# A change to a kernel

A Trainium2 kernel in raw Bass. Each change is traced through the code before it is run; then its result is given, and at the end why.

## The inputs

From the reference program:

~~~python
D_MODEL = 1024
BATCH = 1
SEQ = 128
DEPTH = 2
DEC_BATCH = 1
DEC_SEQ = 256
PAST_LEN = 128
GRID_W = 64
N_ATTN_LAYERS = (DEPTH + 1) // 2
N_FOURIER_LAYERS = DEPTH // 2
HEAD_DIM = 64
ATTN_WIDTH = D_MODEL // 2
N_HEADS = ATTN_WIDTH // HEAD_DIM
N_KV_HEADS = N_HEADS // 4
KV_GROUPS = N_HEADS // N_KV_HEADS
KV_WIDTH = N_KV_HEADS * HEAD_DIM
WINDOW = 128
Q_BLOCK = 128
POOL_WINDOWS = (2, 4, 8, 16)
POOL_GROUPS = len(POOL_WINDOWS)
POOL_WIDTH = D_MODEL // 2
POOL_GROUP_DIM = POOL_WIDTH // POOL_GROUPS
MIX_IN_A = ATTN_WIDTH + 2 * KV_WIDTH + POOL_WIDTH
MIX_OUT_A = ATTN_WIDTH + POOL_WIDTH
FOURIER_GROUPS = 4
FOURIER_WIDTH = D_MODEL
FOURIER_GROUP_DIM = FOURIER_WIDTH // FOURIER_GROUPS
N_EXPERT_GROUPS = 4
EXPERTS_PER_GROUP = 4
N_EXPERTS = N_EXPERT_GROUPS * EXPERTS_PER_GROUP
TOP_K = 2
D_EXPERT = D_MODEL // 2
ROPE_THETA = 10000.0
EPS = 1e-6
NEG = -1e30
kernel_name = "hybrid_dit_window_pool_fourier_hmoe_step"
~~~

The reference program's inputs, by name, type and shape:

~~~text
x_prompt: float32 [1, 128, 1024]
x_sample: float32 [1, 256, 1024]
cache_k: float32 [1, 1, 128, 2, 64]
cache_v: float32 [1, 1, 128, 2, 64]
c: float32 [1, 1024]
c_ctx: float32 [1024]
ada_w: float32 [2, 1024, 6144]
ada_b: float32 [2, 6144]
norm_mix: float32 [2, 1024]
norm_ffn: float32 [2, 1024]
a_w_in: float32 [1, 1024, 1280]
a_q_norm: float32 [1, 64]
a_k_norm: float32 [1, 64]
a_sink: float32 [1, 8]
pool_w: float32 [1, 4, 128, 128]
pool_scale: float32 [1, 512]
a_w_out: float32 [1, 1024, 1024]
f_w_in: float32 [1, 1024, 1024]
f_w_out: float32 [1, 1024, 1024]
router_g_w: float32 [2, 1024, 4]
router_g_b: float32 [2, 4]
router_e_w: float32 [2, 1024, 16]
router_e_b: float32 [2, 16]
moe_w1: float32 [2, 16, 1024, 512]
moe_w3: float32 [2, 16, 1024, 512]
moe_w2: float32 [2, 16, 512, 1024]
~~~

## The kernel

This version passes the check below. Parts that the changes do not touch are left out, as marked.

~~~python
from contextlib import ExitStack
import concourse.bass as bass
from concourse import mybir
import numpy as np
F32 = mybir.dt.float32
F32R = mybir.dt.float32r
BF16 = mybir.dt.bfloat16
I32 = mybir.dt.int32
ALU = mybir.AluOpType
ACT = mybir.ActivationFunctionType
AX = mybir.AxisListType
P = 128
D = 1024
KT = D // P
L = 2
SEQ = 128
DEC = 256
TOK = SEQ + DEC
NT = TOK // P
# ... lines 20 to 30 left out
NE = 16
NG = 4
EPG = 4
DE = 512
FC = DE // P
FG = 4
FD = D // FG
HALF = 512
BLK = 64
PAIRS = 2 * TOK
NPAIR = NE // 2
# ... lines 42 to 47 stand in the diff
GRID_W = 64
WINDOW = 128
LOWEST = -3.0e38
NS = 7
SLOT = KT * HALF
ADA_C = 6 * D // HALF
# ... lines 54 to 59 left out
def constant_columns():
# ... lines 61 to 67 left out
    rows = {
# ... lines 69 to 71 left out
        "limit": BLK * np.arange(1, NTHR + 1),
        "tri": (np.arange(NE)[None, :] < np.arange(NE)[:, None]).astype(float).ravel(),
        "jrow": np.arange(NOV),
        "first": BLK * np.arange(NE),
        "shift": BLK * NE - BLK - BLK * np.arange(NE),
# ... lines 77 to 80 left out
def attention_columns():
    out = {}
    tok = np.arange(DEC)
    half, nf = HD // 2, HD // 4
    freqs = (np.float32(10000.0) ** (-np.arange(nf, dtype=np.float32) / np.float32(nf))).astype(np.float32)
    cos, sin = np.zeros((DEC, HD)), np.zeros((DEC, HD))
    for n, pos in enumerate((tok // GRID_W, tok % GRID_W)):
# ... lines 88 to 147 left out
        self.last = {}
        self.of = {}
    def fill(self, key, who, bank=None, whole=True):
# ... lines 151 to 153 left out
        before = None
        if bank in self.last:
# ... lines 156 to 159 left out
        self.last[bank] = key
# ... lines 161 to 169 left out
    def add(self, key, who, bank=None):
# ... lines 171 to 176 left out
        self.last = {}
# ... lines 178 to 199 left out
        for hh in range(2):
# ... lines 201 to 288 left out
    def values(i, half, between=None):
# ... lines 290 to 345 left out
def build(nc, x_prompt, x_sample, cache_k, cache_v, ada_w,
# ... lines 347 to 376 left out
    with ctx:
# ... lines 378 to 392 left out
        x = sb("x", [P, NT, D])
        h = sb("h", [P, NT, D])
        T = sb("T", [P, KT, TOK])
        Z = sb("Z", [P, 7424])
        gate_b = sb("gate_b", [P, 2, D])
        special = sb("special", [P, max(N_ATT, N_FOUR)])
        cst = sb("cst", [P, N_CONST])
        before_bf, ones_bf = (sb(f"{k}_bf", [P, P], BF16)[:, :] for k in ("before", "ones"))
        Ms = sb("Ms", [P, NT + 1, NE], BF16)
        ada_row = sb("ada_row", [P, 2, HALF])
# ... lines 403 to 431 left out
        zeros = Z[:, at - P - HALF:at]
# ... lines 433 to 460 left out
        aT = zone(FC * 2 * BLK).rearrange("p (k s) -> p k s", k=FC)
# ... lines 462 to 465 left out
        zone(D - HIGH_SPLIT)
        S1 = special[:, 0:NT * QUAD].rearrange("p (t s) -> p t s", t=NT)
        assert at <= 7424
        h_low = sb_over("h_low", [P, NT, D], F32R, "h")
        high_in = NT * QUAD
        assert high_in + 2 * D + HIGH_SPLIT <= N_ATT
        h_high = [sb_over(f"h_high{t}", [P, D], F32R, "special", high_in + t * D) for t in range(2)]
        h_high.append(sb_over("h_high2", [P, HIGH_SPLIT], F32R, "special", high_in + 2 * D))
        h_high.append(sb_over("h_high3", [P, D - HIGH_SPLIT], F32R, "Z", high_at))
# ... lines 475 to 479 left out
        def high_pieces(t, hh):
            cuts = [HALF * hh, HALF * (hh + 1)]
# ... lines 482 to 486 left out
        scratch = special[:, 0:D]
# ... lines 488 to 520 left out
        ys = sb_over("ys", [P, 2, D], F32R, "T")
        Cs = sb_over("Cs", [P, 2, TOK], F32R, "T", 2 * D)
        wg = sb_over("wg", [P, D], F32, "T", D)
# ... lines 524 to 529 left out
            return special[:, a:a + w]
        def four(name):
            a, w = FOUR[name]
            return special[:, a:a + w]
        ident = con("ident")
        banks = [ctx.enter_context(nc.psum_tensor(f"bank{i}", [P, HALF], F32)) for i in range(8)]
# ... lines 536 to 542 stand in the diff
        params_in = sem("params_in")
        x_in = [sem(f"x_in{t}") for t in range(NT)]
        special_in = sem("special_in")
        full = sem("full")
        act_emptied = sem("act_emptied")
        dve_emptied = sem("dve_emptied")
# ... lines 549 to 578 left out
        steps = ("sel_ready",
# ... lines 580 to 589 left out
                 "comb_out",
                 "down_full",
                 "gated_out",
                 "down_high",
                 "down_out",
                 "back_full",
                 "back_out")
        pairs = [{k: sem(f"{k}_{l}") for k in steps} for l in range(L)]
        overs = [{k: sem(f"over_{k}_{l}") for k in steps + ("weights", "done")} for l in range(L)]
# ... lines 599 to 601 left out
                if 0 <= n - n_exp[l] < 3 * NE:
                    return l, (n - n_exp[l]) // 6, (n - n_exp[l]) % 6
        def late_count(n):
            return 16 * sum(expert_item(i) is not None for i in range(n % NS, n + 1, NS))
        def last_use(n, half=1):
            if expert_item(n):
# ... lines 608 to 614 stand in the diff
            for c, m in enumerate(N_WIN):
                if m == n:
                    return full, turn[("z", c, NT - 1)][1]
            for first, keys in ((N_WOUT, [("out", 0, c, NT - 1) for c in range(2)]),
                                (N_FIN, [("uT", 4 * c + 3) for c in range(2)]),
                                (N_FOUT, [("out", 1, c, NT - 1) for c in range(2)])):
# ... lines 621 to 636 left out
        def _(sp):
# ... lines 638 to 669 left out
            for n, src in enumerate(before0):
# ... lines 671 to 675 left out
            for l in range(L):
                n0, s, o = n_exp[l], pairs[l], overs[l]
                if l == 1:
                    for n, src in enumerate(before1):
                        weights(N_MIX1 + n, src)
                def expert(e, k, w):
                    n = n0 + k
                    for half, landed in enumerate((arrived, arrived_late)):
                        sp.wait_ge(*last_use(n - NS, half))
                        cs = slice(SLOT // 2 * half, SLOT // 2 * (half + 1))
                        sp.dma_start(ring[:, n % NS, cs], w[l, e, :, cs]).then_inc(landed[n % NS], 16)
                items = [(0, moe_w1), (1, moe_w1), (0, moe_w3), (1, moe_w3), (0, moe_w2), (1, moe_w2)]
                for p in range(NPAIR - 1):
                    for k, (u, w) in enumerate(items):
# ... lines 690 to 692 left out
                with sp.If(blocks > 0):
                    with sp.Fori(0, NOV) as j:
                        with sp.If(j < blocks):
                            sp.wait_ge(s["down_full"], 2 * (NPAIR - 1))
                            sp.wait_ge(o["done"], j + 1)
                            ex = sp.value_load(plan_i[0:1, bass.ds(j, 1)], min_val=0, max_val=NE - 1)
                            for m, w in enumerate((moe_w1, moe_w3, moe_w2)):
                                sp.dma_start(ring[:, m, :], w[l, bass.ds(ex, 1), :, :].rearrange("a p n -> p (a n)"))\
                                  .then_inc(o["weights"], 16)
                sp.wait_ge(o["done"], blocks + 1)
                p = NPAIR - 1
                for k, (u, w) in enumerate(items):
# ... lines 705 to 720 left out
        def _(act):
            act.dma_start(x[:, 0, :], x_prompt[0]).then_inc(x_in[0], 16)
            def emptied_inc(ins):
                ins.then_inc(act_emptied, 1)
            def rms(s, t):
# ... lines 726 to 731 left out
                act.activation(stat[:, 1, t:t + 1], stat[:, 0, t:t + 1], ACT.Sqrt, scale=1.0 / D, bias=con("eps"))\
                   .then_inc(rms_ready, 1)
            def ada_product(n):
# ... lines 735 to 737 left out
                emptied_inc(act.activation(ada_row[:, n % 2, :], b[:, :], ACT.Copy))
            def ada_read(n):
                l, cc = ADA[n]
                if cc in GATE_CHUNKS:
# ... lines 742 to 744 left out
                    for k in range(2):
                        b = stage_bank(("gate", n, k), act)
                        emptied_inc(act.activation(gate_b[:, k, HALF * (cc % 2):HALF * (cc % 2 + 1)], b[:, :], ACT.Copy))
# ... lines 748 to 784 left out
            def high_part(l, i):
                for hh in range(2):
                    key = ("tokens", l, i, hh)
                    act.wait_ge(full, turn[key][1])
                    for a, e in high_pieces(i, hh):
                        last = act.activation(high(i, a, e), banks[turn[key][0]][:, a - HALF * hh:e - HALF * hh], ACT.Copy)
# ... lines 791 to 799 left out
            def turned(i, half):
                w = SEQ if i == 0 else TOK
                for n in range(4 * half, 4 * half + 4):
# ... lines 803 to 805 left out
                    emptied_inc(act.activation(PT[:, n % 4, 0:w], b[:, 0:w], ACT.Copy))
            def z_copy(cc, i):
                if turn[("z", cc, i)][2] == "act":
                    b = stage_bank(("z", cc, i), act)
                    w, a = W_IN_COLS[cc], sum(W_IN_COLS[:cc])
                    emptied_inc(act.activation(z[:, i, a:a + w], b[:, 0:w], ACT.Copy))
# ... lines 812 to 832 left out
            for g in range(NPG + 1):
                if g < NPG:
# ... lines 835 to 837 left out
                    emptied_inc(act.activation(pooled[:, g % 2, :], b[:, 0:TOK], ACT.Copy))
# ... lines 839 to 847 left out
            emptied_inc(act.activation(kT, b[:, 0:TOK + PAST], ACT.Copy))
            for cc in range(NH // 2):
                b = stage_bank(("qT", cc), act)
                emptied_inc(act.activation(qT[:, cc, :], b[:, 0:TOK], ACT.Copy))
# ... lines 852 to 872 left out
            def moe(l):
                def silu(s, p):
                    act.wait_ge(s["up_full"], 2 * p + 1)
                    act.activation(sil, psA[:, :], ACT.Silu).then_inc(s["silu_out"], 1)
                def comb_copy(s, p, b, w):
                    act.wait_ge(s["comb_full"], p + 1)
                    for k, (a, e) in enumerate(((0, SEQ), (SEQ, TOK))):
                        act.activation(weighted_rows[0:w, a:e], psK[0][0:w, a:e], ACT.Copy, accum_out=row_weight[0:w, b, k:k + 1])
                    act.activation(Cs[0:w, b, :], psK[0][0:w, 0:TOK], ACT.Sign).then_inc(s["comb_out"], 1)
# ... lines 882 to 894 stand in the diff
                    hidden_cols(s, p)
                s, o = pairs[l], overs[l]
                for step in range(4):
                    act.wait_ge(s["gathered"], step + 1)
                    act.activation(xT[:, 0, 2 * step:2 * step + 2, :], psX[step % 2][:, :].rearrange("p (k s) -> p k s", k=2),
                                   ACT.Copy).then_inc(s["x_cols"], 1)
                for p in range(NPAIR - 1):
                    pair(s, p, p % 2)
                    down_high(s, p, 2 * BLK)
                act.wait_ge(plan_ready, l + 1)
                blocks = act.value_load(plan_i[0:1, NOV:NOV + 1], min_val=0, max_val=NOV)
                with act.If(blocks > 0):
                    with act.Fori(0, NOV) as j:
                        with act.If(j < blocks):
                            act.wait_ge(o["up_full"], 2 * j + 1)
                            act.activation(sil, psA[:, :], ACT.Silu).then_inc(o["silu_out"], 1)
                            comb_copy(o, j, 0, BLK)
# ... lines 912 to 918 stand in the diff
                    ada_product(20)
                    rms(2, 1)
                    affine(2, 0)
                    rms(2, 2)
                    ada_product(21)
# ... lines 924 to 927 left out
                    for g in range(FG):
                        b = stage_bank(("uT", 2 * g + 1), act)
                        emptied_inc(act.activation(uT[:, 2 * g + 1, :], b[:, 0:TOK], ACT.Copy))
                    for g in range(FG):
                        for i in range(NT):
                            if turn[("v", i, g)][2] == "act":
                                b = stage_bank(("v", i, g), act)
                                emptied_inc(act.activation(v[:, i, g, :], b[:, 0:VW], ACT.Copy))
                    middle = banks[turn["fM"][0]]
                    def middle_out(g):
                        act.wait_ge(dve_emptied, turn[("fT", 2 * g)][3])
                        return act.activation(T[0:1, 2 * g + 1, :], middle[32 * g:32 * g + 1, 0:TOK], ACT.Copy)\
                                  .then_inc(middle_out_done, 1)
                    for g in range(FG):
                        b = stage_bank(("fT", 2 * g + 1), act)
                        emptied_inc(act.activation(T[:, 2 * g + 1, :], b[:, 0:TOK], ACT.Copy))
# ... lines 944 to 966 left out
        def _(dve):
            def settle():
                dve.drain()
            def emptied_inc(ins):
                ins.then_inc(dve_emptied, 1)
            def bc(ap, *shape):
                return ap.to_broadcast([P, *shape])
            def norm(s, t):
# ... lines 975 to 977 left out
                dve.tensor_scalar(h[:, t, :], x[:, t, :], stat[:, 0, t:t + 1], None, ALU.mult).then_inc(normed, 1)
            def affine(s, t):
# ... lines 980 to 982 left out
                for k in range(4):
                    last = dve.tensor_scalar(T[:, 4 + k, t * P:(t + 1) * P], b[:, k * P:(k + 1) * P],
                                             mcol[:, l, f, 4 + k, 1, c:c + 1], mcol[:, l, f, 4 + k, 0, c:c + 1],
                                             ALU.mult, ALU.add)
                emptied_inc(last)
            def first_affine(j, t):
# ... lines 989 to 991 left out
                for k in (2 * j, 2 * j + 1):
                    last = dve.tensor_scalar(T[:, k, t * P:(t + 1) * P], banks[turn[key][0]][:, k % 4 * P:(k % 4 + 1) * P],
                                             mcol[:, 0, 0, k, 1, c:c + 1], mcol[:, 0, 0, k, 0, c:c + 1], ALU.mult, ALU.add)
# ... lines 995 to 998 left out
            def ada_read(n):
# ... lines 1000 to 1013 left out
                dve.scalar_tensor_tensor(m[:, :, 1, :], m[:, :, 1, :], 1.0, gain, ALU.add, ALU.mult).then_inc(affine_ready, 1)
# ... lines 1015 to 1018 left out
            def low_part(l, i):
                for hh in range(2):
                    dve.wait_ge(h_high_out, 2 * NT * l + 2 * i + hh + 1)
                    b = stage_bank(("tokens", l, i, hh), dve)
                    for a, e in high_pieces(i, hh):
                        last = dve.tensor_tensor(h_low[:, i, a:e], b[:, a - HALF * hh:e - HALF * hh], high(i, a, e), ALU.subtract)
                    emptied_inc(last)
            def gated_add(l):
                dve.wait_ge(act_emptied, turn[("gate", MIX_GATE[l] + 1, 1)][3])
                for hh in range(2):
                    for i in range(NT):
                        b = stage_bank(("out", l, hh, i), dve)
                        cs = slice(HALF * hh, HALF * (hh + 1))
                        n = NT * hh + i
                        gated = scratch[:, HALF * (n % 2):HALF * (n % 2 + 1)]
                        emptied_inc(dve.tensor_tensor(gated, b[:, :], gate_b[:, min(i, 1), cs], ALU.mult))
                        settle()
                        last = dve.tensor_tensor(x[:, i, cs], x[:, i, cs], gated, ALU.add)
# ... lines 1037 to 1054 left out
            def weighted(s, w):
                for t in range(NT):
                    dve.tensor_scalar(CT[:, t, 0:w], con("iota")[:, 0:w], G12[:, 1, t:t + 1], c12[:, 1, t:t + 1],
                                      ALU.is_equal, ALU.mult)
                settle()
                for t in range(NT):
                    last = dve.scalar_tensor_tensor(CT[:, t, 0:w], S1[:, t, 0:w], c12[:, 0, t:t + 1],
                                                    CT[:, t, 0:w], ALU.mult, ALU.add)
# ... lines 1063 to 1066 left out
            def slots_of_tokens():
                dve.tensor_tensor(MG, M12, bc(G.unsqueeze(1), 2, NT, NE), ALU.mult)
# ... lines 1069 to 1071 left out
            def route(l):
                b = stage_bank(("router", l), dve)
                parts = b[:, 0:TOK].rearrange("p (t q n) -> p t n q", t=NT, q=4)[:, :, 0:NG + NE, :]
                emptied_inc(dve.tensor_reduce(lg, parts, AX.X, ALU.add))
# ... lines 1076 to 1085 left out
                dve.tensor_tensor(dg, lgg, bc(mg.unsqueeze(2), NT, NG), ALU.subtract).then_inc(g_shifted, 1)
                dve.tensor_tensor(de, le, every(ml), ALU.subtract).then_inc(g_shifted, 1)
                settle()
                dve.scalar_tensor_tensor(sc4, dg, 0.0, bc(descending, NT, NG), ALU.is_equal, ALU.mult)
                dve.scalar_tensor_tensor(flat(sc16), flat(de), 0.0, by_expert, ALU.is_equal, ALU.mult)
# ... lines 1091 to 1097 left out
                dve.scalar_tensor_tensor(flat(le2), flat(o1), LOWEST, lg[:, :, NG:], ALU.mult, ALU.add)
# ... lines 1099 to 1103 left out
                dve.tensor_tensor(flat(sc16), flat(sc16), by_expert, ALU.mult)
                settle()
                dve.tensor_reduce(ml, sc16, AX.X, ALU.max)
                dve.tensor_tensor(M12[:, 0].rearrange("p t (g e) -> p t g e", g=NG), o1, every(og), ALU.mult)
# ... lines 1108 to 1110 left out
                dve.tensor_tensor(M12[:, 1].rearrange("p t (g e) -> p t g e", g=NG), o2, every(og), ALU.mult)
# ... lines 1112 to 1117 left out
                dve.tensor_scalar(ge, rank, float(BLK), float(BLK * NE), ALU.is_ge, ALU.mult)
# ... lines 1119 to 1125 left out
                one_hot(pairs[l], QUAD)
# ... lines 1127 to 1134 left out
                dve.tensor_tensor(tri_p, bc(ovc.unsqueeze(1), NE, NE),
                                  con("tri").rearrange("p (e f) -> p e f", e=NE), ALU.mult)
                settle()
                dve.tensor_tensor(ee, ee, every(se), ALU.mult)
# ... lines 1139 to 1141 left out
                dve.tensor_tensor(prod, M12, bc(ee.rearrange("p t g e -> p t (g e)").unsqueeze(1), 2, NT, NE), ALU.mult)
                dve.tensor_tensor(incl, ovb, ovc, ALU.add)
                dve.scalar_tensor_tensor(off, ovb, float(BLK), con("shift"), ALU.mult, ALU.add)
# ... lines 1145 to 1147 left out
                dve.tensor_scalar(off, off, -float(BLK * NE), 1.0 / (BLK * NE), ALU.add, ALU.mult)
                settle()
                dve.tensor_tensor(p1, c12[:, 0, :], c12[:, 1, :], ALU.add)
                dve.tensor_tensor(ge, ge, bc(off.unsqueeze(1), NT, NE), ALU.mult)
# ... lines 1152 to 1157 left out
                dve.tensor_tensor(p1, p1, pg, ALU.mult)
                dve.tensor_copy(plan_i[:, :], eidf).then_inc(plan_ready, 1)
                slots_of_tokens()
                dve.tensor_tensor(c12, c12, bc(p1.unsqueeze(1), 2, NT), ALU.mult)
                settle()
                weighted(pairs[l], QUAD)
            def moe(l):
                def gather_out(s, n):
                    dve.wait_ge(s["gathered"], n + 1)
                    q, step = n // 4, n % 4
                    dve.tensor_copy(xT[:, q % 2, 2 * step:2 * step + 2, :],
                                    psX[step % 2][:, :].rearrange("p (k s) -> p k s", k=2)).then_inc(s["x_cols"], 1)
                def hidden(s, p):
                    dve.wait_ge(s["silu_out"], p + 1)
                    dve.wait_ge(s["up_full"], 2 * p + 2)
                    dve.tensor_tensor(a_s, sil, psH[:, :], ALU.mult).then_inc(s["prod_out"], 1)
                def weights_and_gates(s, p, b, w):
                    dve.wait_ge(s["comb_out"], p + 1)
                    dve.tensor_scalar(wg[0:w, :], gate_b[0:w, 0, :], row_weight[0:w, b, 0:1], None, ALU.mult)
                    settle()
# ... lines 1178 to 1209 stand in the diff
                        down_parts(s, p - 1, 2 * BLK)
                    if half == 0 and q + 1 < NQUAD:
                        one_hot(s, QUAD)
                        settle()
                    if q + 1 < NQUAD:
# ... lines 1215 to 1220 left out
                    weights_and_gates(s, p, b, 2 * BLK)
# ... lines 1222 to 1224 left out
                s, o = pairs[l], overs[l]
                dve.sem_inc(o["done"], 1)
                dve.wait_ge(s["gathered"], 4)
                dve.wait_ge(act_emptied, turn[("gate", LAST_GATE[l] + 1, 1)][3])
                for p in range(NPAIR - 1):
                    pair(s, p, p % 2)
                down_parts(s, NPAIR - 2, 2 * BLK)
                dve.wait_ge(plan_ready, l + 1)
                blocks = dve.value_load(plan_i[0:1, NOV:NOV + 1], min_val=0, max_val=NOV)
                with dve.If(blocks > 0):
                    add_back(o, 0, 3 * psK)
                    with dve.Fori(0, NOV) as j:
                        with dve.If(j < blocks):
                            one_hot(o, BLK)
                            settle()
                            weighted(o, BLK)
                            dve.wait_ge(o["gathered"], j + 1)
                            dve.tensor_copy(xT[:, 0, :, 0:BLK], psX[0][:, :].rearrange("p (k s) -> p k s", k=KT))\
# ... lines 1243 to 1245 left out
                            dve.tensor_tensor(a_s, sil, psH[:, :], ALU.mult).then_inc(o["prod_out"], 1)
                            weights_and_gates(o, j, 0, BLK)
                            down_parts(o, j, BLK)
                            add_back(o, j + 1, 3 * psK)
                            dve.drain().then_inc(o["done"], 1)
# ... lines 1251 to 1267 stand in the diff
                        norm(2, i - 1)
            dve.memset(zeros, 0.0).then_inc(zeros_ready, 1)
            dve.wait_ge(small_in, loads[small_in])
            dve.tensor_copy(before_bf, con("before"))
            dve.tensor_copy(ones_bf, con("ones"))
# ... lines 1273 to 1277 left out
            for k, r in enumerate((R_CCTX, R_C)):
# ... lines 1279 to 1306 left out
            dve.tensor_tensor(zq, zq, bc(rq, NT, NQK, HD), ALU.mult)
            settle()
            for i in range(NT):
                dve.tensor_tensor(qk[:, i, 0:AW].rearrange("p (c k d) -> p k c d", k=NKV, d=HD),
                                  z[:, i, 0:AW].rearrange("p (k c d) -> p k c d", k=NKV, d=HD),
                                  bc(qk_gain[:, 0, :].unsqueeze(1).unsqueeze(1), NKV, NH // NKV, HD), ALU.mult)
            kz = zq[:, :, NH:NQK]
            dve.tensor_tensor(qk[:, :, AW:QKW].rearrange("p t (h d) -> p t h d", d=HD), kz,
                              bc(qk_gain[:, 1, :].unsqueeze(1).unsqueeze(1), NT, NKV, HD), ALU.mult)\
# ... lines 1316 to 1318 left out
            for i in (1, 2):
# ... lines 1320 to 1322 left out
                dve.tensor_tensor(r0, zi, bc(cosr, NQK, HD), ALU.mult)
# ... lines 1324 to 1326 left out
                for b2 in range(2):
                    sn = s5[:, :, b2, :].unsqueeze(1)
                    dve.tensor_tensor(r5[:, :, :, b2, :], z5[:, :, :, 1 - b2, :], bc(sn, NQK, 2, HD // 4), ALU.mult)
# ... lines 1330 to 1334 left out
            def scores(i, half):
                w = SEQ if i == 0 else TOK
                a, e = 4 * half, 4 * half + 4
                for n in range(a, e):
                    b = stage_bank(("score", i, n), dve)
                    out = heads(i, n, n + 1)[:, 0, :]
                    if i == 0:
                        emptied_inc(dve.tensor_scalar(out, b[:, 0:w], HD ** -0.5, None, ALU.mult))
                    else:
                        m = att("mask")[:, (i - 1) * TOK:i * TOK]
                        emptied_inc(dve.scalar_tensor_tensor(out, b[:, 0:w], HD ** -0.5, m, ALU.mult, ALU.add))
# ... lines 1346 to 1355 left out
                dve.tensor_scalar(nmx, mx, -1.0, None, ALU.mult)
                dve.tensor_tensor(es, sink[:, a:e], mx, ALU.subtract).then_inc(p_max, 1)
            def normalize(i, half):
# ... lines 1359 to 1365 left out
                for n in range(4):
                    pr = heads(i, 4 * half + n, 4 * half + n + 1)[:, 0, 0:w]
                    last = dve.tensor_scalar(pr, pr, den[:, n:n + 1], None, ALU.mult)
# ... lines 1369 to 1410 left out
            for g in range(FG):
                halves_apart("uT", g, uT, ALU.add, ALU.subtract)
# ... lines 1413 to 1417 left out
            for g in range(FG):
                halves_apart("fT", g, T, ALU.subtract, ALU.add)
# ... lines 1420 to 1423 left out
        def _(pe):
# ... lines 1425 to 1435 left out
            def ada_product(n):
# ... lines 1437 to 1444 left out
                for k in range(KT):
# ... lines 1446 to 1448 left out
                    last = pe.matmul(b[32 * q:32 * q + 32, :], cond[:, k, :], w[:, k, :],
                                     start=(k < 4), stop=(k >= 4 and not gate), skip_group_check=True)
                if gate:
                    for q in range(4):
                        r = (l * ADA_C + cc) * 4 + q
                        last = pe.matmul(b[32 * q:32 * q + 32, q * P:(q + 1) * P],
                                         ident[0:N_BROWS, r:r + 1].to_broadcast([N_BROWS, 32]), brows[:, :],
                                         start=False, stop=True, skip_group_check=True)
# ... lines 1457 to 1518 left out
            def route(l):
                pe.wait_ge(params_in, loads[params_in])
                logits = begin(("logits", l))
                for t in range(NT):
# ... lines 1523 to 1525 left out
                    for k in range(KT):
                        q = k % 4
                        cs = slice(t * P, (t + 1) * P)
                        last = pe.matmul(logits[32 * q:32 * q + 32, cs], router_w[:, l, k, :], T[:, k, cs],
                                         start=(k < 4), stop=(k >= 4), skip_group_check=True)
# ... lines 1531 to 1544 left out
                pe.matmul(b[:, 0:(NT + 1) * NE], before_bf, Ms.rearrange("p t e -> p (t e)"),
                          start=True, stop=False, skip_group_check=True)
                for t in range(NT):
                    later = NT - t
                    last = pe.matmul(b[:, (t + 1) * NE:(NT + 1) * NE], ones_bf,
                                     Ms[:, t, :].unsqueeze(1).to_broadcast([P, later, NE]),
                                     start=False, stop=(t == NT - 1), skip_group_check=True)
# ... lines 1552 to 1554 left out
            def moe(l):
                s, o = pairs[l], overs[l]
# ... lines 1557 to 1559 left out
                def first_gather():
                    for t in range(NT):
                        pe.wait_ge(s["sel_ready"], t + 1)
                        for part in range(2):
                            if (t, part) == (NT - 1, 1):
                                pe.wait_ge(dve_emptied, turn[("tokens", l, NT - 1, 1)][3])
                            for k in range(2):
                                rows_ = (high(t, k * P, (k + 1) * P), h_low[:, t, k * P:(k + 1) * P])[part]
                                last = pe.matmul(psX[0][:, k * QUAD:(k + 1) * QUAD], rows_, Sel[:, t, 0:QUAD],
                                                 start=(t + part + k == 0), stop=(t == NT - 1 and part == 1),
                                                 skip_group_check=True)
                    last.then_inc(s["gathered"], 1)
                def gather(s, out, k0, k1, w):
                    for k in range(k0, k1):
                        for t in range(NT):
                            for part in range(2):
                                rows_ = (high(t, k * P, (k + 1) * P), h_low[:, t, k * P:(k + 1) * P])[part]
                                last = pe.matmul(out[:, (k - k0) * w:(k - k0 + 1) * w], rows_, Sel[:, t, 0:w],
                                                 start=(t == 0 and part == 0), stop=(t == NT - 1 and part == 1))
                    last.then_inc(s["gathered"], 1)
                def gather_step(n):
# ... lines 1581 to 1585 left out
                    gather(s, psX[step % 2], 2 * step, 2 * step + 2, QUAD)
                def up_part(out, b, s0, ws, k0, k1):
                    for k in range(k0, k1):
                        for u, w in enumerate(ws):
                            last = pe.matmul(out[BLK * u:BLK * (u + 1), :], xT[:, b, k, s0 + BLK * u:s0 + BLK * (u + 1)],
                                             w[:, k, :], start=(k == 0), stop=(k == KT - 1), skip_group_check=True)
                    return last
                def middle(s):
                    for k in range(FC):
                        last = pe.transpose(psA[:, k * P:(k + 1) * P], a_s[:, k * P:(k + 1) * P], ident)
                    last.then_inc(s["mid_full"], 1)
                def combine_rows(s, s0, w):
# ... lines 1598 to 1614 stand in the diff
                    added = (p - 1) * (2 * NT)
                    def arrive(k, half):
                        for n in (n0 + 6 * p + k, n0 + 6 * p + k + 1):
                            if half:
                                pe.wait_ge(arrived_late[n % NS], late_count(n))
                            else:
# ... lines 1621 to 1634 left out
                    def backs(n0, n1):
                        for n in range(n0, n1):
                            if n == 0:
                                pe.wait_ge(s["down_out"], 2 * p)
                                pe.wait_ge(s["comb_out"], p + 1)
# ... lines 1640 to 1645 left out
                            if n == 5:
                                pe.wait_ge(s["back_out"], added + 1)
                            back(s, n, 1 - b, 2 * BLK, psB[n])
# ... lines 1649 to 1652 left out
                    s0 = 2 * BLK * half
                    up(psA, 0)
                    if half == 0:
                        pe.wait_ge(s["weighted"], q + 1)
                    if p >= 2:
                        pe.wait_ge(s["back_out"], added)
                    combine_rows(s, s0, 2 * BLK)
# ... lines 1660 to 1663 left out
                    up(psH, 2)
# ... lines 1665 to 1669 left out
                    middle(s)
                    if first:
                        gather_step(4 * (q + 1) + 2 * half + 1)
                    else:
                        backs(2, 2 * NT)
# ... lines 1675 to 1701 stand in the diff
                pe.wait_ge(act_emptied, marks[l]["act"])
                pe.wait_ge(dve_emptied, marks[l]["dve"])
                for p in range(NPAIR - 1):
                    pair(p)
                pe.wait_ge(plan_ready, l + 1)
                blocks = pe.value_load(plan_i[0:1, NOV:NOV + 1], min_val=0, max_val=NOV)
                with pe.If(blocks > 0):
                    pe.wait_ge(s["comb_out"], NPAIR - 1)
                    pe.wait_ge(s["down_out"], 2 * (NPAIR - 1))
                    pe.wait_ge(s["back_out"], (NPAIR - 2) * 2 * NT)
                    pe.wait_ge(s["act_cols"], NPAIR - 1)
                    for n in range(2 * NT):
                        if n >= 2:
                            pe.wait_ge(o["back_out"], n - 1)
                        back(o, n, 0, 2 * BLK, psK[n % 2])
                    with pe.Fori(0, NOV) as j:
                        with pe.If(j < blocks):
                            pe.wait_ge(o["sel_ready"], j * NT + NT)
                            gather(o, psX[0], 0, KT, BLK)
                            pe.wait_ge(o["x_cols"], j + 1)
                            pe.wait_ge(o["weights"], j * 48 + 48)
                            ow = [ring[:, m, :].rearrange("p (k n) -> p k n", k=KT) for m in range(3)]
                            up_part(psA, 0, 0, ow[0:1], 0, KT).then_inc(o["up_full"], 1)
                            up_part(psH, 0, 0, ow[1:2], 0, KT).then_inc(o["up_full"], 1)
                            pe.wait_ge(o["weighted"], j + 1)
                            pe.wait_ge(o["prod_out"], j + 1)
                            middle(o)
                            combine_rows(o, 0, BLK)
                            pe.wait_ge(o["act_cols"], j + 1)
                            for hh in range(2):
                                for k in range(FC):
                                    done = down(k, hh, ow[2:])
                                done.then_inc(o["down_full"], 1)
                            pe.wait_ge(o["comb_out"], j + 1)
                            pe.wait_ge(o["down_out"], 2 * j + 2)
                            for n in range(2 * NT):
                                pe.wait_ge(o["back_out"], j * (2 * NT) + (2 * NT + n - 1))
                                back(o, n, 0, BLK, psK[n % 2])
                pair(NPAIR - 1)
            pe.wait_ge(zeros_ready, 1)
            for _ in range(3):
                pe.matmul(banks[7][:, :], zeros[:, 0:P], zeros[:, P:P + HALF], start=True, stop=True)
# ... lines 1744 to 1750 left out
            for _ in range(2):
                pe.matmul(banks[7][:, 0:HALF // 2], zeros[:, 0:P], zeros[:, P:P + HALF // 2], start=True, stop=True)
# ... lines 1753 to 1773 left out
            def keep_warm(n, w=HALF):
# ... lines 1775 to 1778 left out
            keep_warm(1, HALF // 2)
# ... lines 1780 to 1816 left out
            for g in range(NPG):
                b = begin(("pool", g))
                cs = slice(U0 + g * P, U0 + (g + 1) * P)
                pe.matmul(b[:, 0:SEQ], z[:, 0, cs], att("band_ctx")[:, g * P:(g + 1) * P], start=True, stop=True)
                bl = att("band_lat").rearrange("p (g s t) -> p g s t", g=NPG, s=2)
                for q in range(2):
                    last = pe.matmul(b[:, SEQ:TOK], z[:, 1 + q, cs], bl[:, g, q, :], start=(q == 0), stop=(q == 1))
# ... lines 1824 to 1843 left out
            def scores(i, half):
                for n in range(4 * half, 4 * half + 4):
# ... lines 1846 to 1849 left out
                    rows_ = slice(HD * kv, HD * (kv + 1))
# ... lines 1851 to 1853 left out
            def values(i, half, between=None):
# ... lines 1855 to 1862 left out
                def products(n):
                    done_by(("PT", i, n + 1))
                    for k, kt in enumerate(keys):
                        for kv in range(NKV):
# ... lines 1867 to 1869 left out
                            last = pe.matmul(out, vals, PT[:, (n + kv) % 4, k * P:(k + 1) * P],
                                             start=(k == 0), stop=(k == len(keys) - 1), skip_group_check=True)
# ... lines 1872 to 2006 left out
~~~

## The check

Each version is built for the chip and then run in the instruction-level simulator with its race detector on. The run must end, and the outputs must be finite and agree with the reference within bounds. A version can fail by a data race, a semaphore race, a deadlock, NaN or inf, wrong values, a read of memory that it has not written, or a refusal by the build. The simulator fills memory that was never written with NaN and refuses most reads of bytes that still belong to an earlier tile.

## Change 1, to the kernel above

~~~diff
--- before.py
+++ after.py
@@ -42,6 +42,7 @@
 QUAD = 4 * BLK
 HIGH_SPLIT = 768
 NQUAD = NE // 4
+END_PARTS = [(0, HALF), (HALF, HALF + HALF // 2), (HALF + HALF // 2, D)]
 NOV = (PAIRS - NE) // BLK
 NTHR = -(-TOK // BLK) - 1
 EPS = 1e-6
@@ -536,7 +537,7 @@
         psA, psH = banks[0:2]
         psX, psD, psK = banks[2:4], banks[4:6], banks[6:8]
         psB = [*psK, *psX, psH, psK[0]]
-        psB_end = [*psK, psD[0], *psK, psD[1]]
+        psB_end = [*psK, *psX, psH, psA, psD[0], *psK]
         arrived = [sem(f"arrived{i}") for i in range(NS)]
         arrived_late = [sem(f"arrived_late{i}") for i in range(NS)]
         small_in = sem("small_in")
@@ -608,7 +609,7 @@
                 l, p, m = expert_item(n)
                 if m < 4:
                     return pairs[l]["up_full" if half else "up_half"], 2 * p + m // 2 + 1
-                return pairs[l]["down_full"], 2 * p + half + 1
+                return pairs[l]["down_full"], 2 * p + half + 1 + (p == NPAIR - 1 and half)
             for m in range(len(ADA)):
                 if ada_at(m) == n:
                     return full, turn[("ada", m)][1]
@@ -882,13 +883,10 @@
                 def hidden_cols(s, p):
                     act.wait_ge(s["mid_full"], p + 1)
                     act.activation(aT, psA[:, :].rearrange("p (k s) -> p k s", k=FC), ACT.Copy).then_inc(s["act_cols"], 1)
-                def high_rows(s, w, hh):
-                    cs = slice(HALF * hh, HALF * (hh + 1))
-                    return act.activation(ys[0:w, 0, cs], wg[0:w, cs], ACT.Copy)
-                def down_high(s, p, w):
-                    for hh in range(2):
-                        act.wait_ge(s["gated_out"], 2 * p + hh + 1)
-                        high_rows(s, w, hh).then_inc(s["down_high"], 1)
+                def down_high(s, p, w, parts=((0, HALF), (HALF, D))):
+                    for n, (a, e) in enumerate(parts):
+                        act.wait_ge(s["gated_out"], 2 * p + n + 1)
+                        act.activation(ys[0:w, 0, a:e], wg[0:w, a:e], ACT.Copy).then_inc(s["down_high"], 1)
                 def pair(s, p, b):
                     silu(s, p)
                     comb_copy(s, p, b, 2 * BLK)
@@ -912,7 +910,7 @@
                             hidden_cols(o, j)
                             down_high(o, j, BLK)
                 pair(s, NPAIR - 1, 1)
-                down_high(s, NPAIR - 1, 2 * BLK)
+                down_high(s, NPAIR - 1, 2 * BLK, END_PARTS)
             for l in range(L):
                 if l == 1:
                     rms(2, 0)
@@ -1178,32 +1176,33 @@
                     dve.scalar_tensor_tensor(wg[0:w, :], gate_b[0:w, 1, :], row_weight[0:w, b, 1:2], wg[0:w, :],
                                              ALU.mult, ALU.add)
                     settle()
-                def gated_half(s, p, w, hh):
-                    cs = slice(HALF * hh, HALF * (hh + 1))
-                    dve.wait_ge(s["down_full"], 2 * p + hh + 1)
-                    dve.tensor_tensor(wg[0:w, cs], psD[hh][0:w, :], wg[0:w, cs], ALU.mult).then_inc(s["gated_out"], 1)
-                def low_half(s, p, w, hh):
-                    cs = slice(HALF * hh, HALF * (hh + 1))
-                    dve.wait_ge(s["down_high"], 2 * p + hh + 1)
-                    dve.tensor_tensor(ys[0:w, 1, cs], wg[0:w, cs], ys[0:w, 0, cs], ALU.subtract).then_inc(s["down_out"], 1)
+                def gated_part(s, p, w, n, a, e):
+                    dve.wait_ge(s["down_full"], 2 * p + n + 1)
+                    dve.tensor_tensor(wg[0:w, a:e], psD[a // HALF][0:w, a % HALF:a % HALF + e - a], wg[0:w, a:e], ALU.mult)\
+                       .then_inc(s["gated_out"], 1)
+                def low_part_of(s, p, w, n, a, e):
+                    dve.wait_ge(s["down_high"], 2 * p + n + 1)
+                    dve.tensor_tensor(ys[0:w, 1, a:e], wg[0:w, a:e], ys[0:w, 0, a:e], ALU.subtract).then_inc(s["down_out"], 1)
                 def down_parts(s, p, w):
                     for hh in range(2):
-                        gated_half(s, p, w, hh)
+                        gated_part(s, p, w, hh, HALF * hh, HALF * (hh + 1))
                     settle()
                     for hh in range(2):
-                        low_half(s, p, w, hh)
+                        low_part_of(s, p, w, hh, HALF * hh, HALF * (hh + 1))
                 def add_back(s, p, out):
                     for n in range(2 * NT):
                         dve.wait_ge(s["back_full"], p * (2 * NT) + (n + 1))
                         a = x[:, n // 2, HALF * (n % 2):HALF * (n % 2 + 1)]
                         dve.tensor_tensor(a, a, out[n][:, :], ALU.add).then_inc(s["back_out"], 1)
                     settle()
-                def last_back(j):
-                    i, hh = j % NT, j // NT
-                    a = x[:, i, HALF * hh:HALF * (hh + 1)]
+                def last_back(n, i):
+                    a, e = END_PARTS[n]
+                    j = NT * n + i
                     dve.wait_ge(s["back_full"], (NPAIR - 1) * 2 * NT + j + 1)
-                    ins = dve.tensor_tensor(a, a, psB_end[j][:, :], ALU.add)
-                    ins.then_inc(s["back_out"], 1)
+                    dve.tensor_tensor(x[:, i, a:e], x[:, i, a:e], psB_end[j][:, 0:e - a], ALU.add)\
+                       .then_inc(s["back_out"], 1)
+                def end_part(op, n):
+                    op(s, NPAIR - 1, 2 * BLK, n, *END_PARTS[n])
                 def pair(s, p, b):
                     q, half = p // 2, p % 2
                     if 0 < p < NPAIR - 1:
@@ -1251,17 +1250,20 @@
                     dve.memset(Cs[:, 0, :].bitcast(F32), 0.0)
                 dve.drain().then_inc(sums_ready, 1)
                 pair(s, NPAIR - 1, 1)
-                gated_half(s, NPAIR - 1, 2 * BLK, 0)
-                settle()
-                low_half(s, NPAIR - 1, 2 * BLK, 0)
-                last_back(0)
-                last_back(1)
-                gated_half(s, NPAIR - 1, 2 * BLK, 1)
-                last_back(2)
-                settle()
-                low_half(s, NPAIR - 1, 2 * BLK, 1)
+                end_part(gated_part, 0)
+                settle()
+                end_part(low_part_of, 0)
+                end_part(gated_part, 1)
+                last_back(0, 0)
+                end_part(low_part_of, 1)
+                last_back(0, 1)
+                end_part(gated_part, 2)
+                last_back(0, 2)
+                end_part(low_part_of, 2)
                 for i in range(NT):
-                    last_back(NT + i)
+                    last_back(1, i)
+                for i in range(NT):
+                    last_back(2, i)
                     settle()
                     dve.sem_inc(x_ready, 1)
                     if l == 0 and i > 0:
@@ -1598,17 +1600,19 @@
                     for t in range(NT):
                         last = pe.transpose(psK[0][0:w, t * P:(t + 1) * P], CT[:, t, s0:s0 + w], ident)
                     last.then_inc(s["comb_full"], 1)
-                def down(k, hh, ws):
+                def down(k, hh, ws, a=0, e=HALF):
                     for u, w2 in enumerate(ws):
-                        last = pe.matmul(psD[hh][BLK * u:BLK * (u + 1), :], aT[:, k, BLK * u:BLK * (u + 1)], w2[:, FC * hh + k, :],
-                                         start=(k == 0), stop=(k == FC - 1), skip_group_check=True)
+                        last = pe.matmul(psD[hh][BLK * u:BLK * (u + 1), a:e], aT[:, k, BLK * u:BLK * (u + 1)],
+                                         w2[:, FC * hh + k, a:e], start=(k == 0), stop=(k == FC - 1), skip_group_check=True)
                     return last
+                def back_columns(s, t, a, e, b, w, bank):
+                    for part in range(2):
+                        last = pe.matmul(bank[:, 0:e - a], Cs[0:w, b, t * P:(t + 1) * P], ys[0:w, part, a:e],
+                                         start=(part == 0), stop=(part == 1))
+                    last.then_inc(s["back_full"], 1)
                 def back(s, n, b, w, bank):
-                    t, hh = n // 2, n % 2
-                    for part in range(2):
-                        last = pe.matmul(bank[:, :], Cs[0:w, b, t * P:(t + 1) * P],
-                                         ys[0:w, part, HALF * hh:HALF * (hh + 1)], start=(part == 0), stop=(part == 1))
-                    last.then_inc(s["back_full"], 1)
+                    hh = n % 2
+                    back_columns(s, n // 2, HALF * hh, HALF * (hh + 1), b, w, bank)
                 def pair(p):
                     q, half, b = p // 2, p % 2, p % 2
                     first, last, late = p == 0, p == NPAIR - 1, p >= NPAIR - 2
@@ -1675,27 +1679,34 @@
                         pe.wait_ge(s["gated_out"], 2 * p)
                     pe.wait_ge(s["act_cols"], p + 1)
                     ws = weights(4)
-                    def last_backs(hh):
-                        pe.wait_ge(s["down_out"], 2 * p + hh + 1)
+                    def last_backs(n):
+                        pe.wait_ge(s["down_out"], 2 * p + n + 1)
                         for t in range(NT):
-                            j = NT * hh + t
-                            if j >= 3 and j < 5:
-                                pe.wait_ge(s["back_out"], (NPAIR - 1) * 2 * NT + j - 2)
-                            back(s, 2 * t + hh, 1, 2 * BLK, psB_end[j])
+                            j = NT * n + t
+                            if j > 6:
+                                pe.wait_ge(s["back_out"], (NPAIR - 1) * 2 * NT + j - 6)
+                            back_columns(s, t, *END_PARTS[n], 1, 2 * BLK, psB_end[j])
                     arrive(4, 0)
                     for k in range(FC):
                         done = down(k, 0, ws)
                     done.then_inc(s["down_full"], 1)
                     arrive(4, 1)
-                    if last:
-                        pe.wait_ge(s["comb_out"], NPAIR)
+                    if not last:
+                        for k in range(FC):
+                            done = down(k, 1, ws)
+                        done.then_inc(s["down_full"], 1)
+                        return
+                    pe.wait_ge(s["comb_out"], NPAIR)
                     for k in range(FC):
-                        if last and k == FC - 1:
+                        done = down(k, 1, ws, 0, HALF // 2)
+                    done.then_inc(s["down_full"], 1)
+                    for k in range(FC):
+                        if k == FC // 2:
                             last_backs(0)
-                        done = down(k, 1, ws)
+                        done = down(k, 1, ws, HALF // 2, HALF)
                     done.then_inc(s["down_full"], 1)
-                    if last:
-                        last_backs(1)
+                    last_backs(1)
+                    last_backs(2)
                 first_gather()
                 for n in range(1, 4):
                     gather_step(n)
~~~

### Trace

1. Hunks in order.
 - `END_PARTS` is (0,512), (512,768), (768,1024).
 - `psB_end` becomes nine entries: banks 6, 7, 2, 3, 1, 0, 4, 6, 7.
 - `last_use` for w2 adds 1 for p = 7, half = 1.
 - ACT `down_high` takes parts; the last pair makes three copies into ys and three `down_high` increments.
 - DVE helpers become `gated_part`, `low_part_of`, `last_back(n, i)` and `end_part`. Its tail order is rewritten over psD, wg, ys, x, `gated_out`, `down_out` and `back_out`.
 - PE `down` takes columns a:e, and `back_columns` is split out of `back`. The last pair fills psD[1] as two column groups and issues nine backs.

2. Counts for p = 7. PE increments `down_full` to 15 after `down(k, 0, ws)`, to 16 after columns 0:256 of psD[1], and to 17 after columns 256:512. DVE waits `2 * p + n + 1` = 15, 16, 17. ACT waits `gated_out` 15, 16, 17 and raises `down_high` to the same values. DVE raises `down_out` to 15, 16, 17, and `last_backs(n)` waits for those. All agree. `pairs` is made per layer, so the extra increments do not carry into l = 1.

3. Is the weight slot freed too early? `last_use` gives 15 for half 0 and 14+1+1+1 = 17 for half 1. Half 0 of the slot holds `w2[:, k]` for hh = 0, and half 1 holds `FC + k`, last read by the third group. The prefetch waits for the right reads.

4. Can it deadlock? PE at k = 2 of the third group waits `down_out` 15. DVE reaches that from `down_full` 15 and `down_high` 15, with nothing needed from the third group. Then `gated_part` 1 needs 16, already given. `last_back(0, 0)` needs `back_full` 43, given by j = 0. `gated_part` 2 needs 17, which PE reaches after j = 0..2 and k = 2, 3. No cycle.

5. Back banks. j = 0..6 carry no `back_out` wait. Banks 6, 7, 2, 3 and 1 were last read by the DVE adds of pair 6. The placement of that add in `pair` falls in left-out lines; if it sits there as the comb of waits suggests, it precedes `low_part_of` 0 on DVE, and `add_back` ends in `settle()`. Bank 0 was last read by `hidden_cols`, and `pe.wait_ge(s["act_cols"], p + 1)` covers it. Bank 4 was read by `gated_part` 0, before `down_out` 15. j = 7 reuses bank 6 and waits for 42+1 = 43, the add of j = 0. j = 8 waits for 44, the add of j = 1 on bank 7. Good.

6. Add order on DVE is j = 0, 1, 2, then 3, 4, 5, then 6, 7, 8, equal to PE's order. The widths are `e - a` = 512, 256, 256, matching `bank[:, 0:e - a]`, and every x column gets one add. `x_ready` follows the third part of each i, after `settle()`.

7. Removed settles. The old code had `settle()` between the second gated half and its low half. Now `end_part(gated_part, 1)` reaches `end_part(low_part_of, 1)` through ACT: gated completes and raises `gated_out` 16, ACT copies and raises `down_high` 16, and DVE waits for it. The same holds for part 2. That orders the wg read after its write.

8. wg lies at element D of T, so it is the same memory as `ys[:, 1, :]`. Does `gated_part` 1 write bytes that PE reads in `last_backs(0)`? It writes columns 512:768, while PE reads 0:512. Disjoint. The low write is in place over the same columns. Safe.

9. Numerics of two groups in bank 5. The 0:256 group is finished before `start=(k == 0)` of 256:512 clears the bank's written bits. Only bits are cleared, so the first group's data stays and is not accumulated again. The pause at k = 2 writes other banks, so the bits of columns 256:512 remain set. Values come out right.

10. Who else touches bank 5 while the 256:512 group is open? DVE runs `psD[a // HALF][0:w, a % HALF:...]` with a = 512: it reads psD[1] columns 0:256 on all 128 partitions, waiting only for `down_full` 16. PE raises 16 and goes straight on to `down(k, 1, ws, HALF // 2, HALF)` for k = 0, 1, into the same bank and the same four quadrants.

11. Does something order these? For k = 0, 1: PE waits for `down_out` 15 after them, and that comes before `gated_part` 1 on DVE. But DVE waits for nothing PE raises after k = 1: its next PE wait is `back_full` 43, behind the read. The writes of k = 0, 1 are therefore unordered with the read.

12. For k = 2, 3: PE resumes after six back matmuls, having waited only for `down_out` 15. The read happens after that increment on DVE and reports through `gated_out` 16, which PE does not wait for before k = 2. `last_backs(1)` waits for `down_out` 16 only after k = 3. So both directions are open. The six 512-column backs probably keep them apart in time, but that is a duration, not an order.

13. The Trainium skill's page on PSUM says that a TensorE write and a VectorE read in one bank and quadrant at once collide even on disjoint columns, and that guarding must be by bank and quadrant. The old code filled all of psD[1] before `down_full` 16, so the hazard is new.

14. Later phases: banks 0 to 3 are now read by late adds. Whether the next `begin` waits for those reads stands in left-out lines, so nothing is concluded.

15. Weighing: counts, aliases, slots and values close. One open place is bank 5, read by `gated_part` 1 while PE fills its other half with no semaphore between them. A byte-only or purely time-based detector could let it through, since the columns are disjoint and the backs give slack. A bank-wise ordering check would stop there. The forecast is a data race by PSUM bank conflict.

Verdict before the run: it fails with a data race (chance of passing: 38 in 100).

### Result

The version failed with a data race.

~~~text
PsumBankConflict: PSUM bank conflict (core 0): DVE READ(bank5) and the earlier PE WRITE(bank5) both use PSUM bank 5, partitions 0-31, and nothing orders them: the earlier instruction is PE instruction #1368 and engine DVE is only synchronized with PE instructions through #1365.
Prior Instruction I-5154 :  PE Matmult out=[dt.float32@bank5_set+256:[[512, 64], [1, 256]]] in=[dt.float32@ring_49_set+6912:[[28672, 128], [1, 256]], dt.float32@Z_53_set+5248:[[7424, 128], [1, 64]]] start_tensor_calc=False stop_tensor_calc=False tile_size=(128, 64) tile_position=(0, 0) 
Current Instruction I-2392 : DVE TensorTensor wait:S[down_full_0]>=16 out=[dt.float32@wg_88_set+512:[[1024, 128], [1, 256]]] in=[dt.float32@bank5_set:[[512, 128], [1, 256]], dt.float32@wg_88_set+512:[[1024, 128], [1, 256]]] op=AluOpType.mult  update:S[gated_out_0]++1
~~~

## Trying a fix

Steps 10 and 11 found it: PE #1368, the k = 1 write at `bank5_set+256`, is past #1365, where `S[down_full_0]>=16` leaves DVE. The third group needs its own bank: `psA`, free after `act_cols`; the sixth back takes `psD[1]`, free at `down_out` 16.

~~~diff
--- before.py
+++ after.py
@@ -538,5 +538,5 @@
         psX, psD, psK = banks[2:4], banks[4:6], banks[6:8]
         psB = [*psK, *psX, psH, psK[0]]
-        psB_end = [*psK, *psX, psH, psA, psD[0], *psK]
+        psB_end = [*psK, *psX, psH, psD[1], psD[0], *psK]
         arrived = [sem(f"arrived{i}") for i in range(NS)]
         arrived_late = [sem(f"arrived_late{i}") for i in range(NS)]
@@ -1179,5 +1179,6 @@
                 def gated_part(s, p, w, n, a, e):
                     dve.wait_ge(s["down_full"], 2 * p + n + 1)
-                    dve.tensor_tensor(wg[0:w, a:e], psD[a // HALF][0:w, a % HALF:a % HALF + e - a], wg[0:w, a:e], ALU.mult)\
+                    bank = psA if n == 2 else psD[a // HALF]
+                    dve.tensor_tensor(wg[0:w, a:e], bank[0:w, a % HALF:a % HALF + e - a], wg[0:w, a:e], ALU.mult)\
                        .then_inc(s["gated_out"], 1)
                 def low_part_of(s, p, w, n, a, e):
@@ -1601,7 +1602,8 @@
                         last = pe.transpose(psK[0][0:w, t * P:(t + 1) * P], CT[:, t, s0:s0 + w], ident)
                     last.then_inc(s["comb_full"], 1)
-                def down(k, hh, ws, a=0, e=HALF):
+                def down(k, hh, ws, a=0, e=HALF, bank=None):
+                    out = psD[hh] if bank is None else bank
                     for u, w2 in enumerate(ws):
-                        last = pe.matmul(psD[hh][BLK * u:BLK * (u + 1), a:e], aT[:, k, BLK * u:BLK * (u + 1)],
+                        last = pe.matmul(out[BLK * u:BLK * (u + 1), a:e], aT[:, k, BLK * u:BLK * (u + 1)],
                                          w2[:, FC * hh + k, a:e], start=(k == 0), stop=(k == FC - 1), skip_group_check=True)
                     return last
@@ -1704,5 +1706,5 @@
                         if k == FC // 2:
                             last_backs(0)
-                        done = down(k, 1, ws, HALF // 2, HALF)
+                        done = down(k, 1, ws, HALF // 2, HALF, psA)
                     done.then_inc(s["down_full"], 1)
                     last_backs(1)
~~~

The read of bank 5 at `down_full` 16 no longer meets a PE write, and the sixth back enters bank 5 only after `down_out` 16. Bank 0 is read at `down_full` 17, before `down_out` 17. No count changes. The risk lies in later phases: banks 1 and 3 are read by adds after `down_out` 17, and left-out lines decide whether the next fills wait. That could show as a second conflict, but a pass is more likely. Chance of passing: 70 in 100.

The patched version passed the check.

The run confirms that no conflict is left in the check, later phases included; the patched version was not run on a chip. The patch cures the fault: the third group writes bank 0, so bank 5 is complete when `down_full` reaches 16. It adds no wait and keeps the three parts and the early backs. The third group did not strictly need its own bank: a PE wait for `gated_out` 16 before that group would also order the read before its writes; this was not run. The two bank moves, of the third group and of the sixth back, were not tested apart.

## Why change 1 failed

Accesses by two engines to one PSUM bank and quadrant must be ordered, whatever the columns; the message and the Trainium skill's page on PSUM say so. Before the change, one increment after all of psD[1] gave that order.

The fault could also show on a chip (not run): where the two overlap, that page gives a `PSUM_COLLISION` error and mostly wrong data for the reader. Nothing but timing would prevent the overlap.

The trace in hindsight. The forecast of the trace was right. Steps 10, 11 and 13 decided it, and they hold. Step 5 rested on left-out lines for where pair 6's adds stand, and step 14 left the later phases open; the patched version passed with those lines as they are. The result settles step 15's doubt: this detector goes by bank and partitions, so disjoint columns do not excuse the pair. The race of step 12, k = 2 and 3 against the read, is not named by the message. The patched version has neither race, since its third group writes bank 0.

To carry over. When a matmul output that filled one PSUM bank is split into column groups signalled separately, check whether another engine can read the finished group while PE still writes the rest of that bank in the same quadrant. Either the semaphore covers the last of those writes, or PE waits for the read before it writes on, or the groups take separate banks.
